# A change to a kernel

A Trainium2 kernel in raw Bass. Each change is traced through the code before it is run; then its result is given, and at the end why.

## The inputs

From the reference program:

~~~python
D_MODEL = 1024
BATCH = 1
SEQ = 512
DEPTH = 1
DEC_BATCH = 1
DEC_SEQ = 1024
PAST_LEN = 128
D_RNN = 1280
N_LRU_BLOCKS = 8
LRU_BLOCK = D_RNN // N_LRU_BLOCKS
LRU_C = 8.0
LRU_CONV_W = 4
LRU_CONV_PAD = (2, 1)
HEAD_DIM = 128
N_HEADS = D_MODEL // HEAD_DIM
N_KV_HEADS = 2
GROUP = N_HEADS // N_KV_HEADS
WINDOW = 128
BLOCK = 128
N_BUCKETS = 32
MAX_DISTANCE = 128
Q_DIM = N_HEADS * HEAD_DIM
KV_DIM = N_KV_HEADS * HEAD_DIM
D_FF = 3 * D_MODEL
FFN_CONV_W = 3
FFN_CONV_PAD = (1, 1)
ALPHA = (2.0 * DEPTH) ** 0.25
BETA = (8.0 * DEPTH) ** -0.25
LN_EPS = 1e-5
NEG_INF = -1e30
SPLIT_SIZES = (D_RNN, D_RNN, Q_DIM, KV_DIM, KV_DIM, D_MODEL, D_MODEL)
SPLIT_IDX = tuple(sum(SPLIT_SIZES[:i + 1]) for i in range(len(SPLIT_SIZES) - 1))
D_IN = sum(SPLIT_SIZES)
V_OFF = 2 * D_RNN + Q_DIM + KV_DIM
kernel_name = "hybrid_rglru_swa_encoder"
~~~

The reference program's inputs, by name, type and shape:

~~~text
x_prompt: float32 [1, 512, 1024]
x_sample: float32 [1, 1024, 1024]
rel_table: float32 [32, 8]
w_in: float32 [1, 1024, 6144]
b_in: float32 [1, 6144]
w_lru_conv: float32 [1, 4, 1280]
b_lru_conv: float32 [1, 1280]
w_rg_a: float32 [1, 2, 8, 160, 160]
b_rg_a: float32 [1, 2, 8, 160]
w_rg_x: float32 [1, 2, 8, 160, 160]
b_rg_x: float32 [1, 2, 8, 160]
lru_lambda: float32 [1, 2, 1280]
w_lru_out: float32 [1, 1280, 1024]
attn_sink: float32 [1, 8]
w_attn_out: float32 [1, 1024, 1024]
w_o: float32 [1, 1024, 1024]
b_o: float32 [1, 1024]
ln1_g: float32 [1, 1024]
ln1_b: float32 [1, 1024]
w_up: float32 [1, 1024, 6144]
b_up: float32 [1, 6144]
w_ffn_conv: float32 [1, 3, 6144]
b_ffn_conv: float32 [1, 6144]
w_down: float32 [1, 3072, 1024]
b_down: float32 [1, 1024]
ln2_g: float32 [1, 1024]
ln2_b: float32 [1, 1024]
~~~

## The kernel

This version passes the check below. Parts that the changes do not touch are left out, as marked.

~~~python
import math
from contextlib import ExitStack, contextmanager
import numpy as np
import concourse.bass as bass
from concourse import mybir
F32 = mybir.dt.float32
F32R = mybir.dt.float32r
ALU = mybir.AluOpType
ACT = mybir.ActivationFunctionType
P = 128
D_MODEL = 1024
KD = D_MODEL // P
# ... lines 13 to 19 left out
KV = 2
GROUP = HEADS // KV
D_FF = 3 * D_MODEL
FT = D_FF // P
FG = 4
NG = FT // FG
CH = 512
# ... lines 27 to 34 left out
SEQS = (1024, 512)
NAMES = ("x_sample", "x_prompt")
TMAX = max(SEQS)
# ... lines 38 to 50 left out
MIX_AT = (LEAD, LEAD_AT[1] + LEAD)
# ... lines 52 to 93 left out
PE_ORDER = ("A11", "S2", "S1", "A12", "S3", "S4", "A22")
DONE_ORDER = ("A11", "A12", "S2", "S1", "A22", "S3", "S4")
NEXT_ADDED = ("S1", "S2", "S3", "S4")
FIRST_DONE = ("A11", "A12", "A22", "S2", "S1", "S3", "S4")
ADDED_ORDER = ("S1", "S3", "S2", "S4")
TAIL_ORDER = ("S2", "S1", "S3", "S4")
PLAIN_TILES = ("A11", "A12", "A22")
FORM_AT = ({"A11": "C4", "S2": "C5", "S1": "C6", "A12": "C7", "S3": "F0", "S4": "F1", "A22": "C0"},
           {"A11": "C1", "S2": "F2", "S1": "F3", "A12": "F4", "S3": "C3", "S4": "C2", "A22": "G"})
FORM_BANKS = ((0, 1, 2), (4, 5, 6))
HALF_FT = FT // 2
PRODUCTS = ("A11.B11", "A12.B21", "S2.T2", "S1.T1", "S3.T3", "S4.B22", "A22.T4")
BANKS_OF = (0, 4, 0, 4, 0, 4, 0)
FRESH = ("A11.B11", "A12.B21", "S1.T1")
TILEWISE = ("A22.T4",)
STEPS = HALF_FT * len(PRODUCTS)
RING = 4
RAWS = 5
LAST_K = 2
def first_step(name):
    return HALF_FT * PRODUCTS.index(name)
def product_of(s):
    return PRODUCTS[s // HALF_FT]
# ... lines 117 to 122 left out
for _j in range(HALF_FT // 2):
    S_AT[18 + 2 * _j], S_AT[19 + 2 * _j] = ("S1", _j), ("S2", _j)
# ... lines 125 to 130 left out
T_GROUPS = HALF_FT * CH // T_COLS
# ... lines 132 to 136 left out
    return S_ADDS.index((name, k // 2)) + 1
RAW_UP = FIRST["mlp"] // 2
def kept_split(s):
    return s >= 2 * HALF_FT and s % 3 != 0
# ... lines 141 to 148 stand in the diff
def splits_kept(s, ring):
    return sum(1 for r in range(s + 1) if kept_split(r) and r % ring == s % ring)
SHORT_ROUNDS = [("W", s) for s in range(W_AHEAD)]
for _s in range(STEPS):
    if _s + W_AHEAD in RAW_STEPS:
        SHORT_ROUNDS.append(("W", _s + W_AHEAD))
# ... lines 155 to 161 stand in the diff
    ctx = ExitStack()
    with ctx:
        base = 16512
        spot = [base]
# ... lines 166 to 291 left out
        def half(q, slot, t):
# ... lines 293 to 317 left out
        acc_down = place("acc_down", [P, TMAX // P, D_MODEL], at=at_h)
# ... lines 319 to 321 left out
        w_raw = [place(f"w_raw{i}", [P, CH], at=at_raw + 2048 * i) for i in range(RAWS)]
        kept_at = {"A21": [at_w + 8192 * c for c in range(3)],
                   "A12": [at_x + 8192 * c for c in range(3)],
                   "A11": [at_x + 24 * 1024 + 8192 * c for c in range(3)],
                   "A22": [at_x + 56 * 1024, at_h + 32 * 1024, at_h + 40 * 1024]}
# ... lines 327 to 351 left out
        z1_dram = scratch("z1_dram", (SEQS[0] // P, P, D_MODEL))
        h_dram = scratch("h_dram", (FT, P, SEQS[0]))
        f_dram = scratch("f_dram", (STEPS - 2 * HALF_FT, P, 2, CH))
        t_dram = {n: scratch(f"{n}_dram", (HALF_FT, P, CH)) for n in ("T1", "T2", "T3", "T4")}
# ... lines 356 to 376 left out
        consts_in = sem("consts_in")
# ... lines 378 to 414 left out
        shift_ready = PerSeq("shift_ready")
        exp_done = PerSeq("exp_done")
        probs_ready = PerSeq("probs_ready")
# ... lines 418 to 434 left out
        x_tok_in = [PerSeq(f"x_tok_in{i}") for i in range(4)]
# ... lines 436 to 456 left out
        out_stored = [sem(f"out_stored{i}") for i in range(2)]
# ... lines 458 to 476 left out
        class Reused:
            def __init__(self, s, before):
                self.sem, self.before = s, before
            def need(self, eng, value):
                eng.wait_ge(self.sem, self.before + value)
        blocks_all = KV * SEQS[0] // P
        raw_landed = [Reused(z[0], 16 * KD) for z in (*gate_loaded, *mix_stored)] + [Reused(y_in[4][0], 16)]
        t_made = Reused(q_ready[0], 2 * RT)
        t_in = [Reused(input_gated[0], RT), Reused(u_split[0], RT)]
# ... lines 486 to 491 stand in the diff
        rest_made = Reused(t_made.sem, t_made.before + T_GROUPS)
        rest_saved = [Reused(t_stored[z].sem, t_stored[z].before + 64 * t_uses(T_GROUPS, z)) for z in range(2)]
        short_raw_in = [Reused(y_in[i][1], 32) for i in range(RT // 2 - 1)] + [Reused(y_in[RT // 2 - 1][1], 16)]
        short_kept_in = [Reused(z[1], 0) for z in (*z_stored, *z_loaded)] + [Reused(z[1], 16 * KD) for z in (*gate_loaded, *mix_stored)]
        short_rounded = Reused(down_rounded, 2 * STEPS)
        short_w_split = Reused(sem("short_w_split"), 0)
        short_h_split = Reused(s_split, 4 * FAST)
        short_h_summed = Reused(form_added, 4 * FAST)
        short_used = Reused(step_used, STEPS)
# ... lines 501 to 508 left out
        class Order:
            def __init__(self, eng, s):
                self.eng, self.sem, self.count, self.turns = eng, s, 0, 0
            def __call__(self, ins):
                self.count += 1
                ins.then_inc(self.sem, 1)
                self.eng.wait_ge(self.sem, self.turns + self.count)
# ... lines 516 to 519 left out
            def need(self, value):
                self.eng.wait_ge(self.sem, value)
            @contextmanager
            def loop(self, n, per):
                before = self.count
                with self.eng.Fori(0, n) as i:
# ... lines 526 to 530 left out
        def end_phase(eng, number, wait=True):
            eng.drain().then_inc(phase_end, 1)
            if wait:
                eng.wait_ge(phase_end, 3 * number)
# ... lines 535 to 564 left out
        def group_free(eng, q, p):
            if p >= (2 + AHEAD if q else 2):
                last = proj_order[p - 2]
                if last[0] == "u":
                    eng.wait_ge(raw_read[q], channel_at[last[1:]] + 1)
                else:
                    eng.wait_ge(proj_evac[q], gelu_at[last] + 1)
# ... lines 572 to 581 left out
        def sum_tile(q, tt):
            return acc[:, tt, :] if q else acc_down[:, tt, :]
# ... lines 584 to 607 left out
        def wait_pair_slots(eng, j):
            if isinstance(j, int) and j == 0:
                eng.wait_ge(back[0], 2 * KD)
                for i in range(2):
                    eng.wait_ge(z_stored[i][0], 16 * (KD // 2 + 4))
            elif isinstance(j, int) and j == 1:
                eng.wait_ge(slab_done, first_slab(0, "mlp") + 6)
            else:
                eng.wait_ge(form_used, 7 * j - 8)
        def kept_tile(name, k):
            return kept[name][k // CHUNK][:, k % CHUNK, :]
        def kept_landed(eng, name, c):
            if name == "A11" and c == 0:
                pair_in[0].need(eng, 48)
# ... lines 622 to 628 stand in the diff
        def h_source(s):
            name, k = product_of(s).split(".")[0], s % HALF_FT
            if s < RING:
                return H_down[s][:, 1, :].bitcast(F32)
            return kept_tile(S_HOME.get(name, name), k)
# ... lines 634 to 636 left out
        def short_h(s):
            name, k = product_of(s).split(".")[0], s % HALF_FT
            return short_tile(S_HOME.get(name, name), k // CHUNK)[:, k % CHUNK, :]
        def short_w_ready(eng, s):
            if kept_split(s):
                short_kept_in[s % W_RING].need(eng, 16 * splits_kept(s, W_RING))
            else:
                short_w_split.need(eng, raws_split(s))
        def out_sem(q, tt):
            return out_stored[0 if tt in (0, SEQS[q] // P - 1) else 1]
        def out_count(q):
            return 2 * (q + 1), sum(T // P - 2 for T in SEQS[:q + 1])
# ... lines 649 to 661 left out
        def stack_rests(eng, q, T, h, jj):
            eng.wait_ge(u_split[q], channel_at[(h, REST_TILE)] + 1)
            rows = slice(REST * jj, REST * (jj + 1))
            for n, src in enumerate((ur_head, ur_tail, ur_head)):
                eng.dma_start(u_stack[REST * n:REST * (n + 1), 0:T].bitcast(F32), src[rows, 0:T].bitcast(F32)).then_inc(stack_moved[q], 16)
        def move_rest_gates(eng, q, T, h, jj):
            eng.wait_ge(gate_evac[q], 5 * (HALF * h + jj + 1) + gate_banks(T))
            for m in range(4):
                eng.dma_start(sigr[m][REST * jj:REST * (jj + 1), 0:T],
# ... lines 671 to 675 left out
        def store_y(eng, q, T, h, jj):
            tile, number = feature_tile(h, jj), 5 * h + jj
            eng.wait_ge(y_ready[q], number + 2)
            eng.dma_start(y_dram[q][tile, :, :], tau[number % 2][0][:, 0:T]).then_inc(y_stored[q], 16)
        with nc.Block() as block:
            @block.sync
            def _(sp):
# ... lines 683 to 747 left out
                def load_quarters(j):
# ... lines 749 to 751 left out
                    for n, rows, at in (("B12", k, CH), ("B11", k, 0), ("B22", k + HALF_FT, CH), ("B21", k + HALF_FT, 0)):
# ... lines 753 to 788 left out
                def store_normed(tt):
                    sp.wait_ge(normed[0], tt + 1)
                    sp.dma_start(z1_dram[tt, :, :], acc[:, tt, :]).then_inc(z_stored[tt // 4][0], 16)
# ... lines 792 to 814 left out
                def save_forms(j, side, slab):
                    sp.wait_ge(a_split, 3 * j + 3)
                    for n in PLAIN_TILES:
                        at = slice(0, CH) if n[2] == "1" else slice(CH, 2 * CH)
# ... lines 819 to 840 left out
                def w_source(name, k):
                    if name[0] == "T":
                        return t_dram[name][k, :, :]
                    return A["w_down"][k + (HALF_FT if name[1] == "2" else 0), :, (CH if name[2] == "2" else 0):(2 * CH if name[2] == "2" else CH)]
                def load_w(s):
                    if s >= RAWS:
                        sp.wait_ge(step_split, 2 * (s - RAWS) + 2)
                    sp.dma_start(w_raw[s % RAWS][:, :], w_source(product_of(s).split(".")[1], s % HALF_FT)).then_inc(raw_landed[s % RAWS].sem, 16)
                def load_h(k):
                    sp.dma_start(H_down[k][:, 1, :].bitcast(F32), h_dram[k, :, 0:CH]).then_inc(h_landed[k][0], 16)
                def load_kept(name, c):
                    k0 = CHUNK * c + (HALF_FT if name[2] == "2" else 0)
# ... lines 853 to 859 stand in the diff
                store_h(FAST - 1)
                sp.wait_ge(form_added, 4 * FAST)
                for z in range(2):
                    t_stored[z].need(sp, 64 * t_uses(T_GROUPS, z))
                for s in range(RAWS):
# ... lines 865 to 869 left out
                    load_h(k)
                sp.wait_ge(form_used, 7 * FAST - 6)
                load_h(2)
                sp.wait_ge(form_saved[1][0], FORM_BASE + 24 * FAST)
                load_h(3)
# ... lines 875 to 882 stand in the diff
                        sp.dma_start(f_dram[s - 2 * HALF_FT, :, :, :], w_slot(s)[:, :, :].bitcast(F32)).then_inc(w_kept[s % RING].sem, 16)
# ... lines 884 to 890 stand in the diff
                sp.wait_ge(plain_saved, 16 * 4 * PLAIN)
                for slot in range(4):
                    sp.wait_ge(w_saved[slot], 16 * TOTAL[0][slot])
                sp.wait_ge(wo_saved, 16 * 6)
# ... lines 895 to 897 left out
                sp.wait_ge(step_split, 2 * (first_step("A22.T4") + CHUNK))
                for n, (kind, h, jj) in enumerate(order_lru):
# ... lines 900 to 908 left out
                    if n == 2:
                        for left in range(STEPS - RAWS, STEPS):
# ... lines 911 to 960 left out
                def load_short_raw(s):
                    r = RAW_STEPS.index(s)
                    if r >= RAWS:
                        short_w_split.need(sp, r - RAWS + 1)
                    sp.dma_start(w_raw[r % RAWS][:, :], w_source(product_of(s).split(".")[1], s % HALF_FT)).then_inc(short_raw_in[r % RAWS].sem, 16)
                def load_short_kept(s):
                    short_used.need(sp, s - W_RING + 1)
                    sp.dma_start(W_short[s % W_RING][:, :, :].bitcast(F32), f_dram[s - 2 * HALF_FT, :, :, :]).then_inc(short_kept_in[s % W_RING].sem, 16)
                for n in range(2 * FT):
                    if n == 1:
                        sp.wait_ge(res_taken[1], T // P - 2)
                    if n == 2:
# ... lines 973 to 987 stand in the diff
                pool.sem_inc(split_done, 2)
                def split(s, slot, landed, width, saves):
                    pool.wait_ge(raw_in[slot], landed)
                    pool.wait_ge(slab_done, s + 1)
# ... lines 992 to 994 left out
                    order(pool.tensor_scalar(half(0, slot, 0)[:, 0:width], raw[slot][:, 0:width], 1.0, 1.0, ALU.mult, ALU.mult))
                    return pool.tensor_tensor(half(0, slot, 1)[:, 0:width], raw[slot][:, 0:width],
                                              half(0, slot, 0)[:, 0:width].bitcast(F32), ALU.subtract)
# ... lines 998 to 1006 left out
                if True:
# ... lines 1008 to 1050 left out
                    for k in range(KD):
# ... lines 1052 to 1054 left out
                        elif k < 6:
# ... lines 1056 to 1058 left out
                        head, tail = (half(0, slot_of(0, "w_o", k), t) for t in range(2))
# ... lines 1060 to 1063 left out
                    def split_plain(p, k):
# ... lines 1065 to 1068 left out
                        elif n == 1:
# ... lines 1070 to 1111 left out
            def _(pe):
# ... lines 1113 to 1130 left out
                def slab_lhs(slot, nk_stride=P):
                    return lambda t, k: half(q, slot, t)[:, k * nk_stride:k * nk_stride + P]
# ... lines 1133 to 1137 left out
                for q, T in enumerate(SEQS):
# ... lines 1139 to 1143 left out
                    def gates(h, jj):
# ... lines 1145 to 1147 left out
                        w = [half(q, slot_of(q, "lru", n), t) for t in range(2)]
# ... lines 1149 to 1217 left out
                    for kv in range(KV):
# ... lines 1219 to 1276 left out
                        def turn(n):
                            lo, hi = max(0, n - 1), min(nb, n + 2)
                            blk = kv * nb + n
                            pe.wait_ge(probs_ready[q], blk + 1)
# ... lines 1281 to 1344 left out
                    nt = T // P
# ... lines 1346 to 1373 left out
                    for tt in range(nt // 2, nt):
# ... lines 1375 to 1379 left out
                        for k in range(KD):
# ... lines 1381 to 1385 left out
                            for kk in (range(sum(turns[:k]), sum(turns[:k + 1])) if turns else ()):
                                if kk == 0:
                                    pe.wait_ge(normed[q], nt // 2)
                                    pe.wait_ge(res_taken[q], nt // 2 + 1)
# ... lines 1390 to 1394 left out
                    def up_half(n, side):
# ... lines 1396 to 1399 left out
                        for k in range(KD):
                            for kk in (range(sum(turns[:k]), sum(turns[:k + 1])) if turns else ()):
                                if kk == 0:
                                    pe.wait_ge(normed[q], nt)
# ... lines 1404 to 1411 left out
                    pe.wait_ge(res_taken[q], nt - 1)
                    up_half(0, 0)
                    pe.wait_ge(res_taken[q], nt)
# ... lines 1415 to 1544 left out
                    if q + 1 < len(SEQS):
# ... lines 1546 to 1551 left out
                        pe.wait_ge(down_added[0], drained("A22.T4", 3))
                    else:
                        pe.wait_ge(down_added[q], short_drained("A22.T4", 1))
                    end_phase(pe, end_of(q, "mlp"), wait=False)
            @block.scalar
            def _(act):
# ... lines 1558 to 1573 left out
                for q, T in enumerate(SEQS):
# ... lines 1575 to 1642 left out
                    if q:
                        act.wait_ge(out_stored[1], 16 * out_count(0)[1])
# ... lines 1645 to 1730 left out
                    for kv in range(KV):
# ... lines 1732 to 1746 left out
                        def exps(n):
# ... lines 1748 to 1750 left out
                            act.wait_ge(shift_ready[q], blk + 1)
# ... lines 1752 to 1758 left out
                        def heads_of(n):
# ... lines 1760 to 1769 left out
                            for m in fills(n):
                                half = (m - MIX_AT[kv]) % per_block
# ... lines 1772 to 1832 left out
                    nt = T // P
                    TH = T // 2
                    def load_x_tok(tt):
                        act.dma_start(x_tok[tt % 4], A[f"x{q}"][tt * P:(tt + 1) * P, :]).then_inc(x_tok_in[tt % 4][q], 16)
# ... lines 1837 to 1848 left out
                    def take_back(half):
                        kept = q == 0 and half
                        if kept:
                            act.wait_ge(z_stored[0][0], 16 * (KD // 2 + 4))
                        for k in range(KD):
                            g = half * KD + k
# ... lines 1855 to 1857 left out
                            A1(x1b[:, k, :] if kept else x1[g % 2][:, 0:TH], ps[:, 4 + 2 * half + k % 2, 0:TH], ACT.Identity, scale=col("ln1_g", k),
                               bias=col("ln1_b", k)).then_inc(x1_made[q], 1)
                    for tt in range(nt):
                        if tt == nt - 1:
                            take_back(0)
                        act.wait_ge(var_ready[q], tt + 1)
                        if tt + 4 < nt:
# ... lines 1865 to 1873 left out
                    def long_up():
# ... lines 1875 to 1931 left out
                        def pair_period(j, side, saved=0, ahead=True, early=()):
# ... lines 1933 to 1937 left out
                            if ahead:
                                wait_plain_forms(j + 1, 1 - side, saved)
                                round_plain_form(j + 1, 1 - side, "A11")
                                round_plain_form(j + 1, 1 - side, "A12")
                            if not late:
                                first_product(j, side)
                            if ahead:
                                round_sum(j + 1, 1 - side, "S2")
                                round_sum(j + 1, 1 - side, "S1")
                                act.wait_ge(form_used, 7 * j + 1)
                                act.sem_inc(begun, 1)
                                round_plain_form(j + 1, 1 - side, "A22")
# ... lines 1950 to 1969 left out
                        round_plain_form(0, 0, "A11")
                        round_plain_form(0, 0, "A12")
                        round_plain_form(0, 0, "A22")
                        round_sum(0, 0, "S2")
                        round_sum(0, 0, "S1")
# ... lines 1975 to 1986 left out
                        round_plain_form(1, 1, "A11")
                        round_plain_form(1, 1, "A12")
                        round_sum(1, 1, "S2")
                        round_sum(1, 1, "S1")
                        round_plain_form(1, 1, "A22")
# ... lines 1992 to 1999 left out
                        def round_step(s):
                            slot, name, k = s % RING, product_of(s), s % HALF_FT
# ... lines 2002 to 2004 left out
                            elif s < RING:
# ... lines 2006 to 2012 left out
                            raw_landed[s % RAWS].need(act, 16 * (s // RAWS + 1))
                            A1(w_slot(s)[:, 0, :], w_raw[s % RAWS][:, :], ACT.Copy).then_inc(down_rounded, 1)
                            if s < RING:
                                act.wait_ge(h_landed[slot][0], H_BASE + 16)
                            elif name[0] == "S":
# ... lines 2018 to 2020 left out
                            A1(H_down[slot][:, 0, :], h_source(s), ACT.Copy).then_inc(down_rounded, 1)
                        pair_period(FAST - 1, 1, ahead=False, early=range(RING))
                        gate_centre(FT - 1)
                        gelu(FT - 1)
# ... lines 2025 to 2034 stand in the diff
                        act.wait_ge(t_rounded, 4)
                        act.wait_ge(h_ready, FT)
                        for s in range(6, X_LOADS):
                            round_step(s)
                            if s == 7:
                                load_row(l_down, "b_down", rows_in)
                            if s == 8:
# ... lines 2042 to 2051 stand in the diff
                                act.wait_ge(h_stored, 16 * FT)
                                load_row(l_b2, "ln2_b", affine_in)
                        return round_step
                    def short_up():
                        def evict(p, k):
# ... lines 2057 to 2063 left out
                        def round_w(s):
                            r = RAW_STEPS.index(s)
                            if s >= W_RING:
                                short_used.need(act, s - W_RING + 1)
                            short_raw_in[r % RAWS].need(act, 16 * (r // RAWS + 1))
                            A1(W_short[s % W_RING][:, 0, :], w_raw[r % RAWS][:, :], ACT.Copy).then_inc(short_rounded.sem, 1)
                        def round_h(s):
                            name, k = product_of(s).split(".")[0], s % HALF_FT
# ... lines 2072 to 2075 left out
                            else:
                                act.wait_ge(h_made, k + 1 + HALF_FT * (name[2] == "2"))
                            A1(H_short[s % H_RING][:, 0, :], short_h(s), ACT.Copy).then_inc(short_rounded.sem, 1)
                        def step(s):
                            if s + W_AHEAD in RAW_STEPS:
                                round_w(s + W_AHEAD)
                            round_h(s)
                        for p in range(FT):
# ... lines 2084 to 2086 left out
                            if p == FT - 2:
                                for s in range(W_AHEAD):
                                    round_w(s)
                                for s in range(SHORT_EARLY):
                                    step(s)
                        for s in range(SHORT_EARLY, STEPS):
# ... lines 2093 to 2111 left out
                    if q == 0:
                        h_summed.need(act, len(S_ADDS))
                        for s in range(X_LOADS, STEPS):
# ... lines 2115 to 2117 left out
                            if s == first_step("A22.T4"):
# ... lines 2119 to 2125 left out
                        for tt in range(4, nt):
# ... lines 2127 to 2135 left out
                    store_out(nt - 1)
                    if q + 1 == len(SEQS):
                        for k in range(2):
                            act.wait_ge(out_stored[k], 16 * out_count(q)[k])
                    if q == 0:
                        for slot in range(RING):
                            w_kept[slot].need(act, 16 * sum(1 for s in range(STEPS) if kept_split(s) and s % RING == slot))
                    end_phase(act, end_of(q, "mlp"), wait=False)
            @block.vector
            def _(dve):
# ... lines 2146 to 2188 left out
                for q, T in enumerate(SEQS):
# ... lines 2190 to 2197 left out
                    def convolve(h, jj):
# ... lines 2199 to 2204 left out
                        for k, to, at in ((1, slice(1, T), slice(0, T - 1)), (0, slice(2, T), slice(0, T - 2)),
                                          (3, slice(0, T - 1), slice(1, T))):
# ... lines 2207 to 2412 left out
                    nt = T // P
                    TH = T // 2
                    def prepare(tt):
                        dve.wait_ge(x_tok_in[tt % 4][q], 16 * (tt // 4 + 1))
# ... lines 2417 to 2491 left out
                    def sum_short_h(name, c):
                        a11, a12, a21, a22 = (short_tile(z, c) for z in ("A11", "A12", "A21", "A22"))
                        if name == "S1":
                            dve.wait_ge(h_made, HALF_FT + CHUNK * (c + 1))
                            ins = V.tensor_tensor(a21, a21, a22, ALU.add)
                        elif name == "S2":
                            short_h_split.need(dve, first_step("A11.B11") + CHUNK * (c + 1))
                            short_h_summed.need(dve, SHORT_S.index(("S1", c)) + 1)
                            ins = V.tensor_tensor(a11, a21, a11, ALU.subtract)
                        elif name == "S3":
                            short_h_split.need(dve, first_step("S1.T1") + CHUNK * (c + 1))
                            short_h_summed.need(dve, SHORT_S.index(("S2", c)) + 1)
                            ins = V.tensor_tensor(a21, a22, a11, ALU.subtract)
                        else:
                            short_h_split.need(dve, first_step("A12.B21") + CHUNK * (c + 1))
                            short_h_summed.need(dve, SHORT_S.index(("S2", c)) + 1)
                            ins = V.tensor_tensor(a12, a12, a11, ALU.subtract)
                        ins.then_inc(short_h_summed.sem, 1)
                    def short_drain(name, t):
                        i, half = {"A11.B11": (0, 0), "A12.B21": (0, 0), "S2.T2": (0, 1), "S1.T1": (1, 1), "S3.T3": (1, 1),
                                   "S4.B22": (0, 1), "A22.T4": (1, 0)}[name]
                        total = {"A12.B21": 0, "S4.B22": 5, "S3.T3": 6, "A22.T4": 0}.get(name)
# ... lines 2514 to 2516 left out
                        else:
                            short_used.need(dve, first_step(name) + HALF_FT)
                        bank = ps[:, BANKS_OF[PRODUCTS.index(name)] // 2 + 4 + t, :]
                        to = acc[:, tt, half * CH:(half + 1) * CH]
# ... lines 2521 to 2590 left out
                    def form_add(j, side, n):
                        total = {name: z[:, :] for name, z in form_sum[side].items()}
                        if n == "S1":
                            ins = V.tensor_tensor(total["S1"], weight_raw("A21"), weight_raw("A22"), ALU.add)
                        elif n == "S3":
                            ins = V.tensor_tensor(total["S3"], weight_raw("A11"), weight_raw("A21"), ALU.subtract)
                        elif n == "S2":
                            dve.wait_ge(form_added, 4 * j + 1)
                            ins = V.tensor_tensor(total["S2"], total["S1"], weight_raw("A11"), ALU.subtract)
                        else:
                            dve.wait_ge(form_added, 4 * j + 3)
                            ins = V.tensor_tensor(total["S4"], weight_raw("A12"), total["S2"], ALU.subtract)
# ... lines 2603 to 2607 left out
                    def first_period():
                        wait_sums(1)
                        form_add(1, 1, "S1")
                        form_add(1, 1, "S2")
# ... lines 2612 to 2623 left out
                        split_sum(1, 1, "S2")
                        split_sum(1, 1, "S1")
# ... lines 2626 to 2628 left out
                    def pair_period(j, side, ahead=True, early=()):
# ... lines 2630 to 2646 left out
                        if ahead:
                            split_sum(j + 1, 1 - side, "S2")
                            split_sum(j + 1, 1 - side, "S1")
# ... lines 2650 to 2666 left out
                    def split_step(s):
                        slot = s % RING
                        dve.wait_ge(down_rounded, 2 * s + 1)
                        V.tensor_tensor(w_slot(s)[:, 1, :], w_raw[s % RAWS][:, :], w_slot(s)[:, 0, :].bitcast(F32),
                                        ALU.subtract).then_inc(step_split, 1)
                        dve.wait_ge(down_rounded, 2 * s + 2)
                        V.tensor_tensor(H_down[slot][:, 1, :], h_source(s), H_down[slot][:, 0, :].bitcast(F32),
# ... lines 2674 to 2680 stand in the diff
                    def sum_h(name, j):
                        c = j // 2
                        a11, a12, a21, a22 = (kept[z][c][:, 2 * (j % 2):2 * (j % 2) + 2, :] for z in ("A11", "A12", "A21", "A22"))
                        if name == "S1":
                            kept_landed(dve, "A21", c)
                            ins = V.tensor_tensor(a21, a21, a22, ALU.add)
                        elif name == "S2":
                            kept_landed(dve, "A11", c)
                            dve.wait_ge(step_split, 2 * (first_step("A11.B11") + 2 * j + 2))
                            h_summed.need(dve, sums_made("S1", 2 * j))
                            ins = V.tensor_tensor(a11, a21, a11, ALU.subtract)
                        elif name == "S3":
                            dve.wait_ge(step_split, 2 * (first_step("S1.T1") + 2 * j + 2))
                            h_summed.need(dve, sums_made("S2", 2 * j))
                            ins = V.tensor_tensor(a21, a22, a11, ALU.subtract)
                        else:
                            dve.wait_ge(step_split, 2 * (first_step("A12.B21") + 2 * j + 2))
                            h_summed.need(dve, sums_made("S2", 2 * j))
                            ins = V.tensor_tensor(a12, a12, a11, ALU.subtract)
                        ins.then_inc(h_summed.sem, 1)
                    QUARTER = {"A11.B11": (0, 0, None), "A12.B21": (0, 0, 0), "S1.T1": (4, 1, None), "S2.T2": (0, 1, None),
                               "S4.B22": (0, 1, 5), "S3.T3": (4, 1, 6), "A22.T4": (4, 0, 0)}
                    def drain(name, t):
                        first, half, total = QUARTER[name]
# ... lines 2705 to 2707 left out
                        else:
                            dve.wait_ge(step_used, first_step(name) + HALF_FT)
                        bank = ps[:, BANKS_OF[PRODUCTS.index(name)] + t, :]
                        to = acc_down[:, tt, half * CH:(half + 1) * CH]
# ... lines 2712 to 2720 left out
                    def long_up():
# ... lines 2722 to 2741 left out
                        split_sum(0, 0, "S2")
                        split_sum(0, 0, "S1")
# ... lines 2744 to 2767 left out
                    def long_sum():
                        sum_at = {14: (0, 0), 15: (1, 0), 16: (2, 0), 17: (3, 0), 31: (0, 1), 33: (1, 1), 35: (2, 1), 37: (3, 1),
                                  36: (4, 1), 38: (5, 1), 39: (6, 1), 44: (7, 1), 62: (4, 0), 63: (5, 0), 64: (6, 0), 65: (7, 0)}
                        drain_at = {"A11.B11": (18, 20, 21, 22), "A12.B21": (30, 31, 32, 33), "S2.T2": (41, 42, 43, 45),
                                    "S1.T1": (52, 54, 56, 58), "S3.T3": (65, 66, 67, 68), "S4.B22": range(MEANS, MEANS + 4)}
                        for s in range(6, STEPS):
# ... lines 2774 to 2779 left out
                            if s in S_AT:
                                sum_h(*S_AT[s])
                            for name, at in drain_at.items():
                                if s in at:
# ... lines 2784 to 2794 stand in the diff
                        if tt == 0:
                            dve.wait_ge(affine_in[q], 32)
                        if q == 0 and tt == nt - 1:
                            dve.wait_ge(out_stored[0], 16)
                        order(V.scalar_tensor_tensor(out=row, in0=sum_tile(q, tt), scalar=stat[:, 1:2], in1=(g2 if q else l_g2)[:, :], op0=ALU.add, op1=ALU.mult))
                        dve.wait_ge(std2[q], tt + 1)
                        order(V.reciprocal(stat[:, 3:4], stat[:, 2:3]))
                        tell(V.scalar_tensor_tensor(out=row, in0=row, scalar=stat[:, 3:4], in1=(b2 if q else l_b2)[:, :], op0=ALU.mult, op1=ALU.add),
                             out_ready[q], tt + 1)
# ... lines 2804 to 2806 left out
                    else:
# ... lines 2808 to 2811 left out
                        for tt in range(nt // 2):
                            start_sum(tt)
                        short_pair(1)
                        for tt in range(nt // 2, nt):
# ... lines 2816 to 2818 left out
                        for s in range(W_AHEAD):
                            split_w(s)
                        for s in range(SHORT_EARLY):
                            short_step(s)
                        short_pair(FT - 1)
                        drain_at = {"A11.B11": (16, 17), "A12.B21": (28, 29), "S2.T2": (40, 42), "S1.T1": (52, 53),
                                    "S3.T3": (64, 65), "S4.B22": range(MEANS, MEANS + 2)}
                        for s in range(SHORT_EARLY, STEPS):
                            if s in SHORT_S_AT:
                                sum_short_h(*SHORT_S_AT[s])
# ... lines 2829 to 2833 left out
                            if s == STEPS - 3:
                                write_out(0)
                            short_step(s)
                        write_out(1)
                    if q == 0:
# ... lines 2839 to 2845 stand in the diff
                            short_drain("A22.T4", t)
                            short_mean(2 + t)
                        for tt in range(2, nt):
                            write_out(tt)
                    end_phase(dve, end_of(q, "mlp"), wait=False)
# ... lines 2851 to 2928 left out
~~~

## The check

Each version is built for the chip and then run in the instruction-level simulator with its race detector on. The run must end, and the outputs must be finite and agree with the reference within bounds. A version can fail by a data race, a semaphore race, a deadlock, NaN or inf, wrong values, a read of memory that it has not written, or a refusal by the build. The simulator fills memory that was never written with NaN and refuses most reads of bytes that still belong to an earlier tile. The race detector takes semaphore waits and drains, with what follows from them, as order. Queue order serves between TensorE's matmuls and transposes, except in the row-tile case below; on another engine it does not order a compute instruction's write after an earlier compute instruction's read, whatever the distance. It also counts as data races, when nothing orders them, two engines on one PSUM bank and 32-partition quadrant, reads included; two matmuls from different row tiles of one tiling mode into one bank and quadrant; and two Pool instructions in which different Q7 cores both read or both write the same 16 partitions, the cores being counted from each operand's start partition. A wait on an engine's compute instruction covers its earlier compute instructions. Most reads of SBUF or PSUM bytes last written under another tensor's name are refused, padding included.

## Change 1, to the kernel above

~~~diff
--- before.py
+++ after.py
@@ -141,8 +141,9 @@
 RAW_STEPS = [s for s in range(STEPS) if not kept_split(s)]
 W_RING = 8
 H_RING = 6
-W_AHEAD = 4
-SHORT_EARLY = 4
+W_AHEAD = 2
+SHORT_EARLY = 6
+RAW_AHEAD = 6
 HT = SEQS[1] // 2
 def raws_split(s):
     return sum(1 for r in RAW_STEPS if r <= s)
@@ -155,7 +156,7 @@
     SHORT_ROUNDS.append(("H", _s))
 SHORT_S_AT = {}
 for _c in range(HALF_FT // CHUNK):
-    SHORT_S_AT[4 + 2 * _c], SHORT_S_AT[10 + 4 * _c] = ("S1", _c), ("S2", _c)
+    SHORT_S_AT[6 + 2 * _c], SHORT_S_AT[11 + 4 * _c] = ("S1", _c), ("S2", _c)
     SHORT_S_AT[41 + 4 * _c], SHORT_S_AT[43 + 4 * _c] = ("S3", _c), ("S4", _c)
 SHORT_S = [SHORT_S_AT[_s] for _s in sorted(SHORT_S_AT)]
 def build(nc, A, out):
@@ -486,6 +487,7 @@
         t_stored = [Reused(root_done[0], 2 * RT), Reused(raw_read[0], RT)]
         pair_in = [Reused(stack_moved[0], 48 * BLOCKS), Reused(rest_moved[0], 64 * (BLOCKS + 1)), Reused(y_stored[0], 16 * (RT + 1))]
         own_in = [Reused(rel_stored, 32), Reused(consts_in, 48), Reused(cols_in, 16)]
+        far_in = [own_in[0], Reused(shift_ready[0], blocks_all), Reused(probs_ready[0], blocks_all)]
         h_summed = Reused(exp_done[0], blocks_all)
         w_kept = [Reused(w_saved[i], 16 * TOTAL[0][i]) for i in range(RING)]
         rest_in = [Reused(t_in[z].sem, t_in[z].before + 64 * t_uses(T_GROUPS, z)) for z in range(2)]
@@ -622,7 +624,7 @@
             elif name[1] == "2":
                 pair_in[c].need(eng, 32 if c else 48)
             else:
-                own_in[c].need(eng, 32 if name == "A12" and c else 16)
+                (own_in if name == "A11" else far_in)[c].need(eng, 16)
         def w_slot(s):
             return (W_early if s < RING else W_down)[s % RING]
         S_HOME = {"S1": "A21", "S2": "A11", "S3": "A21", "S4": "A12"}
@@ -853,7 +855,7 @@
                     at = 0 if name[1] == "1" else CH
                     if name[2] == "2" and k0 + CHUNK == FT:
                         sp.wait_ge(h_stored, 16 * FT)
-                    landed_kept = pair_in if name[1] == "2" or (name, c) == ("A11", 0) else own_in
+                    landed_kept = pair_in if name[1] == "2" or (name, c) == ("A11", 0) else own_in if name == "A11" else far_in
                     sp.dma_start(kept[name][c][:, :, :],
                                  h_dram[k0:k0 + CHUNK, :, at:at + CH].rearrange("k p t -> p k t")).then_inc(landed_kept[c].sem, 16)
                 save_forms(FAST - 1, 1, up_slab(FT - 1, 0))
@@ -875,8 +877,8 @@
                 store_h(FT - 2)
                 sp.wait_ge(form_used, 7 * FAST)
                 load_kept("A11", 1)
-                kept_at_step = {5: ("A11", 2), 8: ("A12", 0), 10: ("A12", 1), 12: ("A21", 0), 13: ("A22", 0), 14: ("A11", 0),
-                                15: ("A12", 2), 17: ("A21", 1), 18: ("A22", 1), 21: ("A21", 2), 22: ("A22", 2)}
+                kept_at_step = {5: ("A11", 2), 6: ("A12", 0), 7: ("A12", 1), 8: ("A22", 0), 9: ("A11", 0), 12: ("A21", 0),
+                                13: ("A12", 2), 15: ("A22", 1), 17: ("A21", 1), 20: ("A22", 2), 22: ("A21", 2)}
                 def keep_split(s):
                     if kept_split(s):
                         sp.wait_ge(step_split, 2 * s + 1)
@@ -884,7 +886,7 @@
                 for s in range(RAWS, STEPS):
                     load_w(s)
                     keep_split(s - RAWS)
-                    if s == 7:
+                    if s == 10:
                         store_h(FT - 1)
                     if s in kept_at_step:
                         load_kept(*kept_at_step[s])
@@ -973,15 +975,21 @@
                         sp.wait_ge(res_taken[1], T // P)
                     free = 2 if 2 < n < 5 else 3 - SLABS["w_o"] if n < 5 else n - 5 + 3
                     fetch(s0 + free, FIRST["mlp"] + n, SLOT[n])
-                for k in range(2):
-                    sp.wait_ge(out_stored[k], 16 * out_count(0)[k])
+                    if n == 2 * FT - 6:
+                        for k in range(2):
+                            sp.wait_ge(out_stored[k], 16 * out_count(0)[k])
+                        for s in range(RAWS):
+                            load_short_raw(s)
                 for i in range(RING):
                     w_kept[i].need(sp, 16 * sum(1 for s in range(STEPS) if kept_split(s) and s % RING == i))
-                for s in range(STEPS):
+                for s in range(RAWS, 2 * HALF_FT):
+                    load_short_raw(s)
+                for s in range(2 * HALF_FT, STEPS):
+                    for r in (range(s, s + RAW_AHEAD + 1) if s == 2 * HALF_FT else (s + RAW_AHEAD,)):
+                        if r in RAW_STEPS:
+                            load_short_raw(r)
                     if kept_split(s):
                         load_short_kept(s)
-                    else:
-                        load_short_raw(s)
             @block.gpsimd
             def _(pool):
                 order = Order(pool, pool_step)
@@ -2025,10 +2033,12 @@
                         value_centre(FT - 1)
                         for s in (4, 5):
                             round_step(s)
-                        def load_normed(tt):
+                        def load_normed(tt, at):
                             if tt >= 4:
+                                act.wait_ge(x_tok_in[tt % 4][0], 16 * (nt // 4 + 2))
+                            elif at.start:
                                 act.wait_ge(x_tok_in[tt % 4][0], 16 * (nt // 4 + 1))
-                            act.dma_start(acc_down[:, tt, :], z1_dram[tt, :, :]).then_inc(x_tok_in[tt % 4][0], 16)
+                            act.dma_start(acc_down[:, tt, at], z1_dram[tt, :, at]).then_inc(x_tok_in[tt % 4][0], 16)
                         def load_row(dst, name, landed_rows):
                             act.dma_start(dst[:, :], A[name].partition_broadcast(P)).then_inc(landed_rows[0], 16)
                         act.wait_ge(form_used, 7 * FAST)
@@ -2042,10 +2052,12 @@
                                 load_row(l_g1, "ln1_g", rows_in)
                             if s == 6:
                                 load_row(l_b1, "ln1_b", rows_in)
-                            if 9 <= s < 13:
-                                load_normed(s - 9)
-                            if s in (20, 22, 24, 26):
-                                load_normed(s // 2 - 6)
+                            if 10 <= s < 14:
+                                load_normed(s - 10, slice(0, CH))
+                            if 20 <= s < 24:
+                                load_normed(s - 20, slice(CH, D_MODEL))
+                            if s in (25, 27, 29, 31):
+                                load_normed(4 + (s - 25) // 2, slice(0, D_MODEL))
                             if s == 40:
                                 load_row(l_g2, "ln2_g", affine_in)
                             if s == 42:
@@ -2674,7 +2686,7 @@
                                         ALU.subtract).then_inc(step_split, 1)
                     def start_long_sum(tt, half):
                         part_t = acc_down[:, tt, half * CH:(half + 1) * CH]
-                        dve.wait_ge(x_tok_in[tt % 4][0], 16 * (nt // 4 + tt // 4 + 1))
+                        dve.wait_ge(x_tok_in[tt % 4][0], 16 * (nt // 4 + (3 if tt >= 4 else half + 1)))
                         order(V.scalar_tensor_tensor(out=part_t, in0=part_t, scalar=ALPHA, in1=l_g1[:, half * CH:(half + 1) * CH],
                                                      op0=ALU.mult, op1=ALU.mult))
                         order(V.tensor_tensor(part_t, part_t, l_down[:, half * CH:(half + 1) * CH], ALU.add))
@@ -2784,11 +2796,9 @@
                                     drain(name, at.index(s))
                                     if name == "S4.B22":
                                         long_mean(at.index(s))
-                            if s in (STEPS - 3, STEPS - 1):
-                                write_out((s - STEPS + 3) // 2)
                             split_step(s)
-                        write_out(2)
-                        write_out(3)
+                        for tt in range(3):
+                            write_out(tt)
                     def write_out(tt):
                         stat = last_stat(q, tt)
                         row = out_row(q, tt)
@@ -2839,7 +2849,7 @@
                         for t in range(4):
                             drain("A22.T4", t)
                             long_mean(4 + t)
-                        for tt in range(4, nt):
+                        for tt in range(3, nt):
                             write_out(tt)
                     else:
                         for t in range(2):
~~~

### Trace

1. The hunks, in order.
   - Constants: `W_AHEAD` 4→2, `SHORT_EARLY` 4→6, new `RAW_AHEAD = 6`.
   - `SHORT_S_AT`: S1 at 6, 8, 10 and S2 at 11, 15, 19.
   - New `far_in` over `own_in[0]`, `shift_ready[0]`, `probs_ready[0]`; `kept_landed` and `load_kept` use it for A12.
   - `kept_at_step` is reordered; `store_h(FT - 1)` moves from step 7 to 10.
   - Sync, short sequence: five raw loads move to fetch n = 42, and later raw loads run six steps ahead of kept loads.
   - ScalarE `load_normed` is split by column half, on `x_tok_in[0..3][0]`.
   - `start_long_sum` gets new wait values.
   - `write_out(0..2)` follows the step loop, and `write_out(3)` follows the A22.T4 drains.

2. Sizes: `HALF_FT` = 12 and `STEPS` = 84. Three 8 KiB chunks hold 12 tiles of 2 KiB, so `CHUNK` = 4. `kept_split` is true for s ≥ 24 with s % 3 ≠ 0. `RAW_STEPS` is 0..23, then 24, 27, ..., 81.

3. `far_in` counts. `blocks_all` = 2·1024/128 = 16. The printed waits `shift_ready[q], blk + 1` and `probs_ready[q], blk + 1` end at 16 for sequence 0. A12 c1 brings shift_ready to 32 and A12 c2 brings probs_ready to 32; `need(eng, 16)` asks for 32. A12 c0 is alone on `own_in[0]`. A11 c1 and c2 are now alone on `own_in[1]` and `own_in[2]`, each waited at 16. A21 and A22 return earlier, through `name[1] == "2"`. Writer and waiter pick the same semaphore in every case. Each has one DMA of 16, so no wait is met by a mixture.

4. `pair_in[0]` receives A22 c0 (step 8), A11 c0 (9) and A21 c0 (12), together 48. Every waiter on it asks 48, so the new order among them is harmless. `pair_in[1]` and `pair_in[2]` receive two loads each and are waited at 32.

5. Are the kept chunks in time? The sync queue at s = 12 has waited `step_split` 2·7+2 = 16. DVE needs A21 c0 for S1 at `S_AT[18]`. A12 c0, c1, c2 are wanted by steps 12, 16, 20 and issued at 6, 7, 13. A21 c2 is issued at 22, after `step_split` 36 (step 17), and S1 wants it with j = 4 at step 26. A11 c0 is overwritten by S2 only after its waits. No cycle appears.

6. Is the h data in DRAM? A12 c2 reads rows 20..23 and waits `h_stored` 16·24. It is issued at 13, after `store_h(FT - 1)` at 10, so the wait can be met. A22 c2 at 20 is alike. A12 c1 reads rows 16..19 at s = 7, now ahead of `store_h(FT - 1)`. Issue order does not complete an earlier store: the Trainium skill's page on DMA bandwidth and descriptors says only the completion semaphore orders dependent DMAs. The proof must come from what `store_h(FT - 2)` waited for and how h tiles are recycled. Those lines are left out, so this stays open without a finding.

7. Are the destinations free? A12 c0, c1 and A22 c0, A11 c0 write the `at_x` area at 0, 8, 56 and 24 KiB. `form_used, 7 * FAST` precedes all of them, so the form matmuls that read x are finished. A22 c1 at `at_h` + 32 KiB lies just beyond `acc_down` (8·4 KiB). Other tenants of these bytes are left out. Nothing printed conflicts.

8. `load_normed` for sequence 0, nt = 8: each slot stands at 32. Steps 10..13 load the first halves, giving 48. Steps 20..23 take the `elif at.start` arm (start = 512), wait 16·3 = 48 and give 64. Steps 25, 27, 29, 31 give tt = 4, 5, 6, 7; each waits 16·4 = 64 and gives 80. The third batch has start 0 but takes the `tt >= 4` arm first.

9. `start_long_sum`: tt < 4 half 0 waits 16·(2+1) = 48; half 1 waits 16·(2+2) = 64; tt ≥ 4 waits 16·(2+3) = 80. All agree. First use of half 0 is at step 14, half 1 of tile 0 at 31, tile 4 at 36. Does the second-half DMA collide with the sum on half 0? It writes columns 512..1023 while the sum and the A11.B11 drains touch 0..511, so the bytes are disjoint. Because each later DMA is issued after the earlier value was reached, a wait at 48 cannot be filled by the later load.

10. Short rounding order. ScalarE does W0, W1, then steps 0..5 as W(s+2), H(s). `SHORT_ROUNDS` builds the same order from `W_AHEAD`. Early rounds reach W7 in both versions, so the raw loads needed before `short_pair(FT - 1)` are the same eight. H0..H5 fill six slots, exactly `H_RING`. W8 at step 6 needs `short_used` 1, after the up loop is over. Where H_short slots 4 and 5 lie is left out.

11. `SHORT_S_AT` keys 6, 8, 10, 11, 15, 19, 41, 43, 45, 47, 49, 51 are distinct, and 6 is inside `range(SHORT_EARLY, STEPS)`. S2 c0 at 11 needs 4 H splits with 11 done; c1 at 15 needs 8; c2 at 19 needs 12. S1 at 6 waits `h_made` 16, met by the up phase. S3 c0 at 41 needs 40 H splits with 41 done. The relative order in `SHORT_S` is unchanged.

12. Raw loads: r = 0..4 are issued at n = 42, before any split, into five distinct slots. Their semaphores `y_in[i][1]` belong to the output projection, before this phase. The waits on `out_stored` move with them. r = 5..23 wait `short_w_split` r−4. At s = 24 the range 24..30 loads 24, 27, 30; then s = 27 loads 33, and s = 75 loads 81. At s = 83, 89 is not a raw step. Every raw step is loaded once, in ascending index.

13. Can this queue block itself? At s = 36, raw 42 has index 30 and waits for 26 splits, the last being W27. W27 is split around DVE step 25 and needs `short_used` 20. Kept loads through 35 are already issued. In general raw s+6 waits for the split of s−9, for which everything needed precedes it. Kept s waits `short_used` s−7, meaning step s−8 has released slot s % 8. The first one, 25, waits 18 and depends only on steps 0..17. No cycle.

14. `write_out`. Rows 0..2 are now written after `split_step(83)`. S4.B22 means are taken before that, and `std2` needs only those. A ScalarE `store_out(0)` ahead of `round_step(83)` would deadlock, but the lines around the A22.T4 step there are left out. `write_out(3)` now follows `long_mean(7)`; it is safe if `last_stat` keeps more than four columns sets, and that body is left out too. `write_out(7)` waits `out_stored[0]` 16, from tile 0's store, which comes earlier in tile order. Later row writes cannot overwrite a step operand sooner than before.

15. Weighing: every count printed agrees, namely far_in 16+16, x_tok_in 48/64/80, and the raw and kept rings. The riskiest new access is A12 c1 at step 7, with `write_out(3)` after `long_mean(7)` next. For the split `acc_down` load, the closing line is `16 * (nt // 4 + (3 if tt >= 4 else half + 1))`. No fault follows from printed lines, so the forecast is a pass, with a data race through an unseen buffer as the main alternative.

Verdict before the run: it passes the check (chance of passing: 69 in 100).

### Result

The version passed the check.

## Why change 1 passed

A near version failed with a semaphore race:

~~~text
SemaphoreRace: Activation (I-16271) waits for semaphore $126 consts_in >= 64, which can be met by SP (I-1308) (incremented it to 64) and also by SP (I-1317) (incremented it to 80): on hardware the wait may pass after either.
~~~

From that version to this one:

~~~diff
--- before.py
+++ after.py
@@ -157,5 +157,5 @@
 SHORT_S_AT = {}
 for _c in range(HALF_FT // CHUNK):
-    SHORT_S_AT[4 + 2 * _c], SHORT_S_AT[10 + 4 * _c] = ("S1", _c), ("S2", _c)
+    SHORT_S_AT[6 + 2 * _c], SHORT_S_AT[11 + 4 * _c] = ("S1", _c), ("S2", _c)
     SHORT_S_AT[41 + 4 * _c], SHORT_S_AT[43 + 4 * _c] = ("S3", _c), ("S4", _c)
 SHORT_S = [SHORT_S_AT[_s] for _s in sorted(SHORT_S_AT)]
@@ -488,4 +488,5 @@
         pair_in = [Reused(stack_moved[0], 48 * BLOCKS), Reused(rest_moved[0], 64 * (BLOCKS + 1)), Reused(y_stored[0], 16 * (RT + 1))]
         own_in = [Reused(rel_stored, 32), Reused(consts_in, 48), Reused(cols_in, 16)]
+        far_in = [own_in[0], Reused(shift_ready[0], blocks_all), Reused(probs_ready[0], blocks_all)]
         h_summed = Reused(exp_done[0], blocks_all)
         w_kept = [Reused(w_saved[i], 16 * TOTAL[0][i]) for i in range(RING)]
@@ -624,5 +625,5 @@
                 pair_in[c].need(eng, 32 if c else 48)
             else:
-                own_in[c].need(eng, 32 if name == "A12" and c else 16)
+                (own_in if name == "A11" else far_in)[c].need(eng, 16)
         def w_slot(s):
             return (W_early if s < RING else W_down)[s % RING]
@@ -855,5 +856,5 @@
                     if name[2] == "2" and k0 + CHUNK == FT:
                         sp.wait_ge(h_stored, 16 * FT)
-                    landed_kept = pair_in if name[1] == "2" or (name, c) == ("A11", 0) else own_in
+                    landed_kept = pair_in if name[1] == "2" or (name, c) == ("A11", 0) else own_in if name == "A11" else far_in
                     sp.dma_start(kept[name][c][:, :, :],
                                  h_dram[k0:k0 + CHUNK, :, at:at + CH].rearrange("k p t -> p k t")).then_inc(landed_kept[c].sem, 16)
~~~

The easiest place to break is the earlier load of A12 chunk 1, now at step 7 instead of 10. In the near version that load shares `consts_in` with A11 chunk 1: base 48, A11 brings it to 64, A12 to 80. The A11 consumer waits for 64.

At step 7, `load_w` waits only `step_split` 2·(7−5)+2 = 6, so steps 0 to 2 are split, while A11 chunk 1 is first read at step 4. ScalarE's wait for 64 may therefore still be pending when SP adds the second 16. That is the message: `consts_in >= 64` can be met by the increment to 64 or to 80. SP does not wait for the first load to land before issuing the second.

The kernel before the change also shared the semaphore, but loaded A12 chunk 1 at step 10, after `step_split` 12, when step 5 was split and that wait had passed.

Here `far_in` gives A12 chunks 1 and 2 `shift_ready[0]` and `probs_ready[0]`, base 16 each, and both `load_kept` and `kept_landed` select it. One DMA then fills each wait. The rule is in the message; the Trainium skill's DMA page likewise warns against two DMAs in flight on one semaphore.

On a chip. No chip run of this version is shown, and a pass in the simulator leaves that open.

The trace in hindsight. The forecast was right. Step 3 decided it: A12 chunks 1 and 2 move to `far_in`, each wait asks 16 + 16 = 32, and A11 chunks 1 and 2 stay alone on their semaphores. One sentence of step 13 is too wide: "raw s+6 waits for the split of s−9" holds only from s = 33. At s = 24, 27 and 30 the raws 30, 33 and 36 wait for the splits of W21, W22 and W23, not W15, W18 and W21; these too precede them, so its conclusion stands. Step 9 closes the similar sharing on `x_tok_in`, where ScalarE waits for 48 or 64 before issuing the next load. Step 15 still ranked A12 chunk 1 riskiest without saying that step 7 had lost the order that step 10 gave. Steps 6, 7, 10 and 14 left h-store order, buffer tenants, `H_short` placement, `last_stat` and the ScalarE tail to unprinted lines; the pass settles these for the simulator only, except `last_stat`, where it shows only that the outputs agree within bounds, not that `write_out(3)` after `long_mean(7)` still reads tile 3's mean.

To carry over. When a DMA load is moved earlier and shares a completion semaphore with another load, check that the issuer is still ordered after every wait for the earlier count or after the increments which that wait counted, or that each load has its own semaphore.
